# A change to a kernel

A Trainium2 kernel in Tile. Each change is traced through the code before it is run; then its result is given, and at the end why.

## The inputs

From the reference program:

~~~python
D_MODEL = 1024
BATCH = 1
SEQ = 1024
DEPTH = 1
DEC_BATCH = 8
DEC_SEQ = 8
PAST_LEN = 4096
PAGE_SIZE = 128
N_HEADS = 16
N_KV_HEADS = 4
HEAD_DIM = 64
Q_PER_KV = N_HEADS // N_KV_HEADS
ATTN_WIDTH = N_HEADS * HEAD_DIM
KV_WIDTH = N_KV_HEADS * HEAD_DIM
WINDOW = 128
BLOCK = 128
SSM_WIDTH = D_MODEL // 2
SSM_GROUP = 16
SSM_GROUPS = SSM_WIDTH // SSM_GROUP
SSM_STATE = 64
DT_MIN = 1e-3
DT_MAX = 1e-1
D_FF = 2816
IN_WIDTH = ATTN_WIDTH + 2 * KV_WIDTH + SSM_WIDTH + 2 * D_MODEL
SPLIT_POINTS = (
    ATTN_WIDTH,
    ATTN_WIDTH + KV_WIDTH,
    ATTN_WIDTH + 2 * KV_WIDTH,
    ATTN_WIDTH + 2 * KV_WIDTH + SSM_WIDTH,
    ATTN_WIDTH + 2 * KV_WIDTH + SSM_WIDTH + D_MODEL,
)
RMS_EPS = 1e-6
NEG_BIG = -1e30
kernel_name = 'hybrid_swa_sink_s5_macaron_step'
~~~

The reference program's inputs, by name, type and shape:

~~~text
x_prompt: float32 [1, 1024, 1024]
x_sample: float32 [8, 8, 1024]
cache_k_win: float32 [1, 8, 128, 4, 64]
cache_v_win: float32 [1, 8, 128, 4, 64]
state_ssm_re: float32 [1, 8, 32, 64]
state_ssm_im: float32 [1, 8, 32, 64]
ffn_a_norm: float32 [1, 1024]
ffn_a_gate: float32 [1, 1024, 2816]
ffn_a_up: float32 [1, 1024, 2816]
ffn_a_down: float32 [1, 2816, 1024]
mix_norm: float32 [1, 1024]
w_in: float32 [1, 1024, 4096]
attn_sinks: float32 [1, 16]
ssm_lambda_re: float32 [1, 32, 64]
ssm_lambda_im: float32 [1, 32, 64]
ssm_log_dt: float32 [1, 32]
ssm_b_re: float32 [1, 32, 64, 16]
ssm_b_im: float32 [1, 32, 64, 16]
ssm_c_re: float32 [1, 32, 16, 64]
ssm_c_im: float32 [1, 32, 16, 64]
ssm_d: float32 [1, 512]
glu_a: float32 [1, 512, 1024]
glu_b: float32 [1, 512, 1024]
w_out: float32 [1, 1024, 1024]
ffn_b_norm: float32 [1, 1024]
ffn_b_gate: float32 [1, 1024, 2816]
ffn_b_up: float32 [1, 1024, 2816]
ffn_b_down: float32 [1, 2816, 1024]
final_norm: float32 [1024]
~~~

## The kernel

This version passes the check below. Parts that the changes do not touch are left out, as marked.

~~~python
import math
from contextlib import ExitStack
import concourse.bass as bass
import concourse.tile as tile
from concourse import mybir
F32 = mybir.dt.float32
F32R = mybir.dt.float32r
AF = mybir.ActivationFunctionType
# ... lines 9 to 15 stand in the diff
NG = 32
PI2 = 2.0 * math.pi
C14 = round(PI2 * 2 ** 14) / 2 ** 14
MAG = 1.5 * 2 ** 23
# ... lines 20 to 26 left out
C_ID, C_SW, C_IO, C_SG, C_NS, C_PM, C_N1 = 0, 128, 256, 384, 385, 386, 388
M_P, M_SC, M_SN, M_SEL, C_N2 = 0, 384, 512, 1024, 1088
NEG = -8e30
def constants():
    import numpy as np
    p = np.arange(128)
    c1 = np.zeros((128, C_N1), np.float32)
# ... lines 34 to 51 left out
    return c1, c2
class Kern:
    def __init__(s, ctx, tc, a, o):
        s.ctx, s.tc, s.nc, s.a, s.o = ctx, tc, tc.nc, a, o
        E = ctx.enter_context
        s.cst = E(tc.tile_pool(name="cst", bufs=1))
        s.per = E(tc.tile_pool(name="per", bufs=1))
# ... lines 59 to 64 stand in the diff
        s.np, s.poprate = 0.0, 1.0
        s.rate = 0.0
        s.acc = 0.0
    def bank(s, tag, name):
        return s.psum.tile([128, 512], F32, tag=tag, bufs={"d": 3, "a": 2, "b": 2, "m": 1}[tag], name=name)
    def B(s, shape, name, dt=F32R):
        return s.per.tile(shape, dt, tag="B", bufs=NB, name=name)
    def t(s, name, n=408):
        return s.per.tile([128, n], F32, tag="t", bufs=6, name=name)
    def sm(s, shape, name, dt=F32):
        return s.per.tile(shape, dt, tag="s", bufs=5, name=name)
    def small(s, shape, name, bufs=1):
        return s.per.tile(shape, F32, tag="sm_" + name, bufs=bufs, name=name)
    def dr(s, shape, name):
        return s.dram.tile(shape, F32, name=name)
# ... lines 80 to 91 stand in the diff
    def pop(s, n=1):
        for _ in range(n):
            if s.pending:
                s.pending.pop(0)()
    def flush(s):
        while s.pending:
            s.pending.pop(0)()
    def tiles_of(s, c):
        n = CH[c][1]
        return [(i, min(128, n - i * 128)) for i in range((n + 127) // 128)]
    def consts(s):
        nc = s.nc
        s.c1 = s.cst.tile([128, C_N1], F32, name="c1")
        nc.scalar.dma_start(s.c1[:, C_ID:C_ID + 128], s.a["c1"][:, C_ID:C_ID + 128])
        one = s.cst.tile([128, 1], F32, name="one")
        nc.vector.memset(one, 0.0)
        nc.scalar.activation(one, one, AF.Silu)
        s.id = s.c1[:, C_ID:C_ID + 128]
        s.sgn = s.c1[:, C_SG:C_SG + 1]
        s.gains = s.cst.tile([128, 4, KC], F32, name="gains")
        for i, n in enumerate(("ffn_a_norm", "mix_norm", "ffn_b_norm", "final_norm")):
# ... lines 113 to 129 stand in the diff
        for i, m in s.tiles_of(c):
            s.nc.tensor.transpose(ps[:, i * 128:i * 128 + m], r[:m, i:i + 1].to_broadcast([m, 128]), s.id[:m, :m])
# ... lines 132 to 229 stand in the diff
        if m == 0:
            s.sq[c] = s.t(f"sqsum{ph}_{c}")
            nc.scalar.activation(s.sq[c][:, :n], s.x[m][:, o:o + n], AF.Square)
            return
        t = s.t(f"sqt{ph}_{c}_{m}")
        nc.scalar.activation(t[:, :n], s.x[m][:, o:o + n], AF.Square)
        s.sq_flush()
        s.sqp = c, n, t
    def sq_flush(s):
        if s.sqp:
# ... lines 240 to 246 stand in the diff
        def one():
            ps = s.bank("m", f"ssp{ph}_{c}")
            for i, m in s.tiles_of(c):
                nc.tensor.matmul(ps[:m, i:i + 1], sq[:, i * 128:i * 128 + m], s.ones, start=True, stop=True)
            ms = s.small([128, 3], "ms", 2)
            for i, m in s.tiles_of(c):
                if m < 128:
                    nc.vector.memset(ms[:, i:i + 1], 1.0)
                nc.vector.tensor_scalar(ms[:m, i:i + 1], ps[:m, i:i + 1], 1.0 / D, 1e-6, op0=OP.mult, op1=OP.add)
            st["r"] = s.rstd_of(c, ms, ph)
        def two():
            st["rbc"] = s.spread(c, st["r"], ph)
        def h(k):
# ... lines 260 to 333 stand in the diff
            s.makeh(c)
    def d_unit(s, ph, js, last=None):
        nc = s.nc
        stt = {}
        class U:
            st = stt
            def load(u):
                st = u.st
                for j in js:
# ... lines 343 to 352 stand in the diff
                o, n = CH[c]
                u.n = getattr(u, "n", 0) + 1
# ... lines 355 to 361 stand in the diff
                    order = [(0, 0), (0, 1), (1, 0), (1, 1), (0, 2), (1, 2)] + [(m, c) for m in range(2, KC) for c in range(3)]
                    for i, (m, c) in enumerate(order):
                        yield from u.one(m, c)
                        if i % 2:
                            yield
                    return
                for c in range(3):
                    for m in range(KC):
                        yield from u.one(m, c)
                        s.sq_add(c, m, last[0])
                        yield
                    s.sq_flush()
                    s.pending += s.norm_steps(c, *last)
        return U()
    def last_unit(s, ph, js):
        nc = s.nc
        V, A, TE = nc.vector, nc.scalar, nc.tensor
        u = s.d_unit(ph, js)
        st = u.st
        xt, rs = {}, {}
        def main():
# ... lines 383 to 394 left out
            for i in range(9):
# ... lines 396 to 399 left out
                two = s.small([128, 2], "ssq2", 2)
# ... lines 401 to 413 left out
        def rstd(i, m, two):
            ms, rs[i] = s.small([128, 1], "msf", 2), s.small([128, 1], "rf", 2)
            V.tensor_add(ms[:m], two[:m, 0:1], two[:m, 1:2])
            V.tensor_scalar(ms[:m], ms[:m], 1.0 / D, 1e-6, op0=OP.mult, op1=OP.add)
            nc.gpsimd.tensor_tensor(rs[i][:m], ms[:m], s.mhalf[:m, 0:1], op=OP.pow)
# ... lines 419 to 426 left out
        u.main = main
        return u
    def ssm_setup(s):
        nc, a = s.nc, s.a
        V, A = nc.vector, nc.scalar
# ... lines 432 to 435 left out
        free = list(range(34))
        def P():
# ... lines 438 to 462 left out
        ps = s.bank("m", "lamT")
# ... lines 464 to 476 left out
        for _ in range(4):
            yield
        V.scalar_tensor_tensor(c, ldt, ECORR, p0, op0=OP.mult, op1=OP.mult)
# ... lines 480 to 483 left out
        p1 = P()
        nc.gpsimd.tensor_tensor(p1, e, ld, op=OP.pow)
# ... lines 486 to 497 left out
        hf, z, s2, c2, sn, cs = P(), P(), P(), P(), P(), P()
        V.tensor_scalar(hf, r, 0.5, None, op0=OP.mult)
# ... lines 500 to 506 left out
        V.scalar_tensor_tensor(s2, s2, 1.0, hf, op0=OP.add, op1=OP.mult)
        V.tensor_scalar(c2, c2, 1.0, None, op0=OP.add)
        V.scalar_tensor_tensor(sn, s2, 2.0, c2, op0=OP.mult, op1=OP.mult)
# ... lines 510 to 512 left out
        V.tensor_scalar(t8, ang, 8.0, None, op0=OP.mult)
        p8, q8 = turns(t8)
        yield
        V.tensor_scalar(rhi, p8, M14, None, op0=OP.add)
        V.tensor_scalar(rhi, rhi, M14, None, op0=OP.subtract)
# ... lines 518 to 520 left out
        V.scalar_tensor_tensor(c, ld, ECORR, p1, op0=OP.mult, op1=OP.mult)
# ... lines 522 to 535 left out
        den, rd, nr, fr, fi, t1, t2 = hf, z, s2, c2, sn, cs, ang
# ... lines 537 to 541 left out
        V.tensor_scalar(nr, ar, 1.0, None, op0=OP.subtract)
# ... lines 543 to 553 left out
        def bc(x, n):
            return x.unsqueeze(1).to_broadcast([128, n, 32])
# ... lines 556 to 569 left out
        sg, ns = s.sgn, s.c1[:, C_NS:C_NS + 1]
        V.tensor_copy(s.keep[:, 1, :], AR[:, 8, :])
        V.tensor_scalar(s.keep[:, 2, :], AI[:, 8, :], sg, None, op0=OP.mult)
        V.tensor_scalar(EI, EI, sg, None, op0=OP.mult)
        V.tensor_scalar(AR, AR, ns, None, op0=OP.mult)
# ... lines 575 to 577 left out
        for q in range(8):
# ... lines 579 to 591 left out
            S, W = s.sm([128, 4, 8, 16], f"S{q}"), s.sm([128, 4, 8, 16], f"W{q}")
# ... lines 593 to 607 left out
            C, W = s.sm([128, 4, 9, 16], f"C{q}"), s.sm([128, 4, 9, 16], f"W2{q}")
# ... lines 609 to 668 left out
        s.U = []
# ... lines 670 to 690 left out
        ps = s.bank("m", "h0T")
# ... lines 692 to 699 left out
    def tab_load(s, i):
        g, n = s.batches[i]
        t1, t2, t3 = (s.B([128, n, w], f"tab{x}_{i}", F32) for x, w in ((1, 320), (2, 256), (3, 256)))
# ... lines 703 to 705 left out
    def ssm_core(s):
        nc = s.nc
        V, A = nc.vector, nc.scalar
        s.yd = s.dr([128, NG, 136], "yd")
        batches, tabs, load = s.batches, s.tabs, s.tab_load
        st = {}
        def u(g):
            return s.U[g // 8][:, g % 8, :]
        def front(i):
            g, n = batches[i]
            t1, _, t3 = tabs[i]
# ... lines 717 to 736 left out
            p1, p2 = s.sm([128, n, 137], f"p1_{i}"), s.sm([128, n, 128], f"p2_{i}")
# ... lines 738 to 744 left out
        def back(i):
            g, n = batches[i]
            t1, t2, _ = tabs[i]
            p1, p2 = st[i]
# ... lines 749 to 759 left out
        for _ in range(10):
# ... lines 761 to 775 left out
        V = nc.vector
        f = s.fend
        ps = s.bank("m", "endp")
# ... lines 779 to 794 left out
        ps = s.bank("m", "ends_p")
# ... lines 796 to 803 left out
    def u_unit(s, ms):
        nc = s.nc
        st = {}
        class U:
            def load(u):
                for m in ms:
                    s.wtile(s.a["w_in"][0, :, 1536 + m * 128:1664 + m * 128], f"wu{m}", st, m)
            def prep(u):
                for m in ms:
                    s.wsplit(st, m, [128, KC, 128], f"wu{m}")
# ... lines 814 to 820 stand in the diff
                            nc.sync.dma_start(s.xd[k], s.x[k])
                    for m in ms:
                        ps = s.bank("d", f"psu_{m}_{c}")
                        yield from s.mm3(ps[:, :n], s.hops(st[m], c))
                        if c == 0:
                            ur[m] = s.B([128, 8, 136], f"ur{m}", F32)
                        dst = ur[m].rearrange("p s b -> p b s")
                        np_ = n if c < 2 else 256
                        nc.scalar.activation(dst[:, 8 + o // 8:8 + (o + np_) // 8, :], ps[:, :np_].rearrange("p (b s) -> p b s", s=8), AF.Copy)
# ... lines 830 to 840 left out
    def kv_unit(s):
        nc = s.nc
        st = {}
        class U:
            def load(u):
                for q in range(4):
                    r = s.B([128, 2, 512], f"rkv{q}", F32)
                    nc.sync.dma_start(r, s.a["w_in"][0, q * 256:(q + 1) * 256, 1024:1536].rearrange("(k p) f -> p k f", p=128))
                    st[q] = r
            def prep(u):
                for q in range(4):
                    s.wsplit(st, q, [128, 2, 512], f"wkv{q}")
                    yield
            def main(u):
# ... lines 855 to 868 left out
                for j, n in enumerate(("cache_k_win", "cache_v_win")):
                    nc.sync.dma_start(s.o[4 + j][0, :, 0:120], s.a[n][0, :, 8:128])
        return U()
    def col_unit(s, col, name, evac, end=None):
        st = {}
        class U:
            def load(u):
                s.wtile(s.a["w_in"][0, :, col:col + 128], name, st, 0)
            def prep(u):
# ... lines 878 to 884 stand in the diff
                    yield
                if end:
                    end()
        return U()
# ... lines 889 to 895 left out
    def ga_unit(s, f):
        def evac(c, o, n, ps):
            A = s.nc.scalar
# ... lines 899 to 903 left out
    def q_unit(s, f):
        g, pair = divmod(f, 2)
        def evac(c, o, n, ps):
            A, V = s.nc.scalar, s.nc.vector
            if c == 0:
                s.Q[f] = s.B([128, D], f"qe{f}"), s.B([128, D], f"qo{f}")
            E, O = s.Q[f]
# ... lines 911 to 952 left out
    def attn_period(s, g):
        nc = s.nc
        V, A, TE = nc.vector, nc.scalar, nc.tensor
# ... lines 956 to 964 left out
        for i in range(8):
            sm = s.B([128, 4, 256], f"sm{g}_{i}", F32)
            mx, nm, es, sm4 = (s.small([128, 4], n, 3) for n in ("mx", "nm", "es", "sum4"))
# ... lines 968 to 1023 left out
    def attn_late(s, g, i, sm):
        nc = s.nc
        V, A, TE = nc.vector, nc.scalar, nc.tensor
# ... lines 1027 to 1065 left out
        for _ in range(3):
# ... lines 1067 to 1086 left out
    def attn_sample(s):
        nc, a = s.nc, s.a
        V, A, TE = nc.vector, nc.scalar, nc.tensor
        kn, kc = s.kn, s.kc
        vn, KN = kn[0:64, 512:768], kn[:, 768:1024].rearrange("p (g k) -> p g k", g=4)
        KT, P, PT, Z = {}, {}, {}, {}
        at = s.sm([128, 8, 8, 8], "sat")
# ... lines 1094 to 1101 left out
        def score(b):
# ... lines 1103 to 1108 left out
            mx, mn, nm, es, sm1 = (s.small([128, 1], n, 3) for n in ("smx", "smn", "snm", "ses", "ssum"))
# ... lines 1110 to 1115 left out
        def norm(b):
            p, sm1, es = P[b]
# ... lines 1118 to 1142 left out
        ps = s.bank("b", "knT")
# ... lines 1144 to 1173 left out
    def y_split(s):
        s.yh, s.yl = [], []
        for k in range(4):
            y = s.yr[k].rearrange("p t b -> p b t")
            hi, lo = s.B([128, T], f"yh{k}"), s.B([128, T], f"yl{k}")
# ... lines 1179 to 1185 left out
    def glu_unit(s, m):
        nc = s.nc
        V, A = nc.vector, nc.scalar
        st = {}
        class U:
            def load(u):
                r = s.B([128, 2, 4, 128], f"rglu{m}", F32)
                for i, n in enumerate(("glu_a", "glu_b")):
                    nc.sync.dma_start(r[:, i], s.a[n][0, :, m * 128:(m + 1) * 128].rearrange("(k p) f -> p k f", p=128))
                st[0] = r
                st["ts"], st["m1"] = s.B([128, T], f"tsl{m}", F32), s.B([128, T], f"m1l{m}", F32)
                nc.sync.dma_start(st["ts"], s.tsd[m])
                nc.sync.dma_start(st["m1"], s.m1d[m])
            def prep(u):
                s.wsplit(st, 0, [128, 2, 4, 128], f"wglu{m}")
                g3 = st["m1"][:, D:T].rearrange("p (b t) -> p b t", t=8)
                V.scalar_tensor_tensor(g3, g3, 1.0, s.sat[:, :, m, :], op0=OP.add, op1=OP.mult)
# ... lines 1203 to 1209 stand in the diff
                        yield from s.mm3(ps[:, :n], [(wh[:, i, k, :], wl[:, i, k, :], s.yh[k][:, o:o + n], s.yl[k][:, o:o + n]) for k in range(4)], 6)
                        if i:
                            A.activation(r[:, :n], ps[:, :n], AF.Tanh, scale=0.5)
                        yield
# ... lines 1214 to 1225 stand in the diff
        class U:
            def load(u):
                for m in ms:
                    s.wtile(s.a["w_out"][0, :, m * 128:(m + 1) * 128], f"wo{m}", st, m)
            def prep(u):
                for m in ms:
# ... lines 1232 to 1248 stand in the diff
        while s.np >= 1.0:
            s.np -= 1.0
            s.pop()
        if s.side is not None:
            s.acc += s.rate
            while s.acc >= 1.0:
                s.acc -= 1.0
                if next(s.side, "end") == "end":
                    s.side = None
                    break
    def drain_side(s):
        if s.side is not None:
# ... lines 1261 to 1288 stand in the diff
            if hasattr(u, "end"):
# ... lines 1290 to 1303 stand in the diff
        main = u.main
        def run():
            before()
            yield from main()
        u.main = run
    if after:
        u.end = after
    return u
# ... lines 1312 to 1321 stand in the diff
    s.makeh = makeh
    def side(gen, rate):
        def f():
            s.drain_side()
# ... lines 1326 to 1340 stand in the diff
    gs = [s.gs_unit(m) for m in range(KC)]
    units += gs[:3]
    q = [s.q_unit(f) for f in range(KC)]
    ga = [s.ga_unit(f) for f in range(KC)]
# ... lines 1345 to 1348 left out
    at(q[0], before=attn_begin)
    units += q[:2]
    for g in range(4):
        def period(g=g):
# ... lines 1353 to 1360 left out
            yield from s.y_split()
        blk = [ga[2 * g], ga[2 * g + 1]] + (q[2 * g + 2:2 * g + 4] if g < 3 else gs[3:])
        at(blk[0], before=side(period, 0.8 if g < 3 else 1.3))
        units += blk
    def merge_begin():
        s.drain_side()
    glu = [s.glu_unit(m) for m in range(KC)]
    at(glu[0], before=merge_begin)
# ... lines 1369 to 1391 stand in the diff
        'ssm_lambda_re', 'ssm_lambda_im', 'ssm_log_dt', 'ssm_b_re', 'ssm_b_im', 'ssm_c_re', 'ssm_c_im',
        'ssm_d', 'glu_a', 'glu_b', 'w_out', 'ffn_b_norm', 'ffn_b_gate', 'ffn_b_up', 'ffn_b_down', 'final_norm']
_OUTS = [(1, 1024, 1024), (8, 8, 1024), (1, 1, 128, 4, 64), (1, 1, 128, 4, 64), (1, 8, 128, 4, 64), (1, 8, 128, 4, 64),
         (1, 1, 32, 64), (1, 1, 32, 64), (1, 8, 32, 64), (1, 8, 32, 64)]
def kernel(**inputs):
    import numpy as _np
    import concourse.bacc as _bacc
    from concourse.bass_utils import run_bass_kernel_spmd as _run
    nc = _bacc.Bacc("TRN2", target_bir_lowering=False, num_devices=1)
    c1, c2 = constants()
# ... lines 1402 to 1406 left out
    for i, shape in enumerate(_OUTS):
        outs.append(nc.dram_tensor(f"out_{i}_dram", shape, F32, kind="ExternalOutput").ap())
# ... lines 1409 to 1412 left out
~~~

## The check

Each version is built for the chip and then run in the instruction-level simulator with its race detector on. The run must end, and the outputs must be finite and agree with the reference within bounds. A version can fail by a data race, a semaphore race, a deadlock, NaN or inf, wrong values, a read of memory that it has not written, or a refusal by the build. The simulator fills memory that was never written with NaN and refuses most reads of bytes that still belong to an earlier tile. Tile gives a tile its slot at its first write; tiles of one tag take their slots in the order in which the code first writes them, while other ready work may be reordered; a deadlock over slots is found when the kernel is built. The race detector takes semaphore waits and drains, with what follows from them, as order. Queue order serves between TensorE's matmuls and transposes, except in the row-tile case below; on another engine it does not order a compute instruction's write after an earlier compute instruction's read, whatever the distance. It also counts as data races, when nothing orders them, two engines on one PSUM bank and 32-partition quadrant, reads included; two matmuls from different row tiles of one tiling mode into one bank and quadrant; and two Pool instructions in which different Q7 cores both read or both write the same 16 partitions, the cores being counted from each operand's start partition. A wait on an engine's compute instruction covers its earlier compute instructions. Most reads of SBUF or PSUM bytes last written under another tensor's name are refused, padding included.

## Change 1, to the kernel above

~~~diff
--- before.py
+++ after.py
@@ -9,7 +9,10 @@
 OP = mybir.AluOpType
 D = 1024
 KC = 8
-CH = ((0, 384), (384, 384), (768, 320))
+QC = 272
+HC = 2 * QC
+CH = {0: (0, 384), 1: (384, 384), 2: (768, 320), 10: (0, QC), 11: (QC, QC), 12: (2 * QC, QC), 13: (3 * QC, QC)}
+CP, CQ = (0, 1, 2), (10, 11, 12, 13)
 NFF = 22
 T = 1088
 NB = 43
@@ -59,6 +62,7 @@
         s.psum = E(tc.tile_pool(name="psum", bufs=1, space=bass.MemoryType.PSUM))
         s.dram = E(tc.tile_pool(name="dram", bufs=1, space=bass.MemoryType.DRAM))
         E(tc.manual_schedule())
+        s.hh, s.hl = {}, {}
         s.pending = []
         s.sq, s.sqp = {}, None
         s.side = None
@@ -80,12 +84,12 @@
     def split(s, raw, hi, lo, eng=None):
         s.nc.scalar.activation(hi, raw, AF.Copy)
         (eng or s.nc.vector).tensor_sub(lo, raw, hi.bitcast(F32))
-    def mm3(s, ps, ops, every=8):
+    def mm3(s, ps, ops, every=8, more=False):
         n = 3 * len(ops)
         i = 0
         for wh, wl, xh, xl in ops:
             for w, x in ((wh, xh), (wh, xl), (wl, xh)):
-                s.nc.tensor.matmul(ps, w, x, start=i == 0, stop=i == n - 1)
+                s.nc.tensor.matmul(ps, w, x, start=i == 0 and not more, stop=i == n - 1, skip_group_check=more)
                 i += 1
                 if i % every == 0 and i < n:
                     yield
@@ -113,17 +117,13 @@
             g = s.a[n] if n == "final_norm" else s.a[n][0]
             with nc.allow_non_contiguous_dma(reason="one gain per feature"):
                 nc.gpsimd.dma_start(s.gains[:, i, :], g.rearrange("(k p) -> p k", p=128))
-        s.mhalf = s.cst.tile([128, 3], F32, name="mhalf")
+        s.mhalf = s.cst.tile([128, 5], F32, name="mhalf")
         nc.vector.memset(s.mhalf, -0.5)
         s.ones = s.cst.tile([128, 1], F32, name="ones")
         nc.vector.memset(s.ones, 1.0)
-        s.x = [s.B([128, T], f"x{k}", F32) for k in range(KC)]
-    def htiles(s, ph):
-        s.hh = [s.B([128, T], f"hh{k}_{ph}") for k in range(KC)]
-        s.hl = [s.B([128, T], f"hl{k}_{ph}") for k in range(KC)]
     def rstd_of(s, c, ms, ph):
         r = s.small([128, 3], "rstd", 2)
-        s.nc.gpsimd.tensor_tensor(r, ms, s.mhalf, op=OP.pow)
+        s.nc.gpsimd.tensor_tensor(r, ms, s.mhalf[:, 0:3], op=OP.pow)
         return r
     def spread(s, c, r, ph):
         ps = s.bank("m", f"rbc{ph}_{c}")
@@ -132,98 +132,160 @@
         return ps
     def h_of(s, c, k, rbc, g, eng=None):
         o, n = CH[c]
+        if k not in s.hh:
+            s.hh[k], s.hl[k] = s.B([128, T], f"hh{k}"), s.B([128, T], f"hl{k}")
         t = s.t(f"hraw{g}_{c}_{k}")
         s.nc.vector.scalar_tensor_tensor(t[:, :n], s.x[k][:, o:o + n], s.gains[:, g, k:k + 1], rbc[:, :n], op0=OP.mult, op1=OP.mult)
         s.split(t[:, :n], s.hh[k][:, o:o + n], s.hl[k][:, o:o + n], eng or s.nc.gpsimd)
-    def load_x(s, c):
-        nc = s.nc
-        for i in range(3 * c, 3 * c + 3):
+    def hsplit(s, sub, op, raw, eng):
+        hi, lo = s.B([128, 4, QC], f"{op}h{sub}"), s.B([128, 4, QC], f"{op}l{sub}")
+        s.split(raw, hi, lo, eng)
+        s.hop[sub, op] = hi, lo
+    def hop_steps(s, sub, R):
+        V, P = s.nc.vector, s.nc.gpsimd
+        t = {}
+        def sum(n, a, b, into, eng):
+            def f():
+                x = s.B([128, 4, QC], f"{n}raw{sub}", F32) if into is None else R[into]
+                eng.tensor_sub(x, get(a), get(b))
+                t[n] = x
+            return f
+        def get(k):
+            return t[k] if k in t else R[k]
+        def h(n, k, eng=V):
+            return lambda: s.hsplit(sub, n, get(k), eng)
+        return [h("b11", (0, 0)), sum("t1", (1, 0), (0, 0), None, V), sum("t2", (1, 1), "t1", None, V), h("t2", "t2"), h("t1", "t1"),
+                sum("t3", (1, 1), (1, 0), (1, 0), P), h("b21", (0, 1)), h("t3", "t3"), sum("t4", (0, 1), "t2", (0, 1), P),
+                h("b22", (1, 1)), h("t4", "t4")]
+    def need_op(s, sub, op):
+        while (sub, op) not in s.hop:
+            s.pop()
+        return s.hop[sub, op]
+    def quarters(s, sub):
+        return {(e, i): s.B([128, 4, QC], f"raw{e}{i}_{sub}", F32) for e in range(2) for i in range(2)}
+    def normed(s, c):
+        sub, e = divmod(c - 10, 2)
+        o = CH[c][0]
+        if e == 0:
+            s.R = s.quarters(sub)
+        R = s.R
+        def raw(k, rbc):
+            s.nc.vector.scalar_tensor_tensor(R[e, k // 4][:, k % 4, :], s.x[k][:, o:o + QC], s.gains[:, 2, k:k + 1], rbc[:, :QC], op0=OP.mult, op1=OP.mult)
+        s.pending += s.norm_steps(c, "o", 2, raw)
+        if e:
+            s.pending += s.hop_steps(sub, R)
+            if sub:
+                def spill():
+                    s.x_spill()
+                    s.x = {}
+                s.pending.append(spill)
+    def start(s, g):
+        nc = s.nc
+        V, A, TE = nc.vector, nc.scalar, nc.tensor
+        xt = {}
+        def load(i):
             m = 128 if i < 8 else 64
             t = s.B([128, D], f"xt{i}", F32)
             src = s.a["x_prompt"][0, i * 128:(i + 1) * 128, :] if i < 8 else s.a["x_sample"].rearrange("b t d -> (b t) d")
             nc.sync.dma_start(t[:m], src)
-            s.xt.append((t, m))
-    def start_first(s, prep):
-        nc = s.nc
-        V, A = nc.vector, nc.scalar
-        n = CH[0][1]
-        g = s.gains[:, 0]
-        ssq = s.small([128, 2, 3], "ssq", 2)
-        ps = [s.bank(t, f"xtr0_{k}") for k, t in enumerate("aabbmddd")]
+            xt[i] = t, m
+        for i in range(5):
+            load(i)
+        g.load()
+        for i in range(5, 9):
+            load(i)
+        nc.sync.dma_start(s.c1[:, C_SW:], s.a["c1"][:, C_SW:])
+        X = {(sub, q): s.B([128, 2, HC], f"x{sub}_{q}", F32) for sub in range(2) for q in range(4)}
+        rb = s.B([128, T], "rb", F32)
+        ssq = [s.small([128, 2, 5], f"ssq{i}") for i in range(2)]
+        ms = [s.small([128, 5], f"msx{i}") for i in range(2)]
+        rs = [s.small([128, 5], f"rsx{i}") for i in range(2)]
+        V.memset(ssq[1], 0.5)
         def stats(i):
-            t, _ = s.xt[i]
-            j1, j2 = s.sm([128, 512], f"junk0_{i}"), s.sm([128, 512], f"junka0_{i}")
-            V.scalar_tensor_tensor(j1, t[:, 0:512], 1.0, t[:, 0:512], op0=OP.mult, op1=OP.mult, accum_out=ssq[:, 0, i:i + 1])
-            A.activation(j2, t[:, 512:1024], AF.Square, accum_out=ssq[:, 1, i:i + 1])
-        def xc(k):
+            t, m = xt[i]
+            q, n = divmod(i, 5)
+            j1, j2 = s.sm([128, 512], f"junk{i}"), s.sm([128, 512], f"junka{i}")
+            V.scalar_tensor_tensor(j1[:m], t[:m, 0:512], 1.0, t[:m, 0:512], op0=OP.mult, op1=OP.mult, accum_out=ssq[q][:m, 0, n:n + 1])
+            A.activation(j2[:m], t[:m, 512:1024], AF.Square, accum_out=ssq[q][:m, 1, n:n + 1])
+        def rstd(q):
+            V.tensor_add(ms[q], ssq[q][:, 0, :], ssq[q][:, 1, :])
+            V.tensor_scalar(ms[q], ms[q], 1.0 / D, 1e-6, op0=OP.mult, op1=OP.add)
+            nc.gpsimd.tensor_tensor(rs[q], ms[q], s.mhalf, op=OP.pow)
+        def bc(ps, c, i):
+            q, n = divmod(i, 5)
+            m = xt[i][1]
+            TE.transpose(ps[:, c:c + m], rs[q][:m, n:n + 1].to_broadcast([m, 128]), s.id[:m, :m])
+        def tr(ps, c, i, k):
+            t, m = xt[i]
+            TE.transpose(ps[:, c:c + m], t[:m, k * 128:(k + 1) * 128], s.id[:m, :m])
+        def copy(k, out, ps):
             if k % 2:
-                V.tensor_copy(s.x[k][:, :n], ps[k][:, :n])
+                V.tensor_copy(out, ps)
             else:
-                A.activation(s.x[k][:, :n], ps[k][:, :n], AF.Copy)
-        def h(k):
-            A.activation(s.hh[k][:, :n], s.x[k][:, :n], AF.Copy, scale=g[:, k:k + 1])
-            V.scalar_tensor_tensor(s.hl[k][:, :n], s.x[k][:, :n], g[:, k:k + 1], s.hh[k][:, :n].bitcast(F32), op0=OP.mult, op1=OP.subtract)
-        for i in range(3):
+                A.activation(out, ps, AF.Copy)
+        def raw(sub, R, k, e=None):
+            o = sub * HC
+            for e in range(2):
+                V.scalar_tensor_tensor(R[e, k // 4][:, k % 4, :], X[sub, k // 2][:, k % 2, e * QC:(e + 1) * QC], s.gains[:, 0, k:k + 1],
+                                       rb[:, o + e * QC:o + (e + 1) * QC], op0=OP.mult, op1=OP.mult)
+        def spill(sub, q):
+            nc.sync.dma_start(s.xd[2 * q:2 * q + 2, :, sub * HC:(sub + 1) * HC].rearrange("k p t -> p k t"), X[sub, q])
+        ps = [s.bank(t, f"xtr0_{k}") for k, t in enumerate("aabbdddm")]
+        for i in range(4):
             for k in range(KC):
-                nc.tensor.transpose(ps[k][:, i * 128:(i + 1) * 128], s.xt[i][0][:, k * 128:(k + 1) * 128], s.id)
-        for i in range(3):
+                tr(ps[k], i * 128, i, k)
             stats(i)
-        ms = s.small([128, 3], "ms", 2)
-        V.tensor_add(ms, ssq[:, 0, :], ssq[:, 1, :])
-        V.tensor_scalar(ms, ms, 1.0 / D, 1e-6, op0=OP.mult, op1=OP.add)
-        rs = s.rstd_of(0, ms, "s")
-        for k in range(0, KC, 2):
-            xc(k)
-            xc(k + 1)
-            h(k)
-            if k == 0:
-                next(prep)
-            h(k + 1)
+        stats(4)
+        rstd(0)
+        for k in range(KC):
+            copy(k, X[0, k // 2][:, k % 2, 0:512], ps[k])
+        p4 = [s.bank(t, f"xtr4_{h}") for h, t in enumerate("aa")]
+        for h in range(2):
+            for k in range(4):
+                tr(p4[h], k * 128, 4, 4 * h + k)
+        rp = [s.bank("b", f"rbp{i}") for i in range(2)]
+        for i in range(4):
+            bc(rp[0], i * 128, i)
+        bc(rp[1], 0, 4)
+        A.activation(rb[:, 0:512], rp[0], AF.Copy)
+        A.activation(rb[:, 512:640], rp[1][:, 0:128], AF.Copy)
+        for k in range(KC):
+            x = p4[k // 4][:, (k % 4) * 128:(k % 4) * 128 + 128]
+            copy(k, X[0, k // 2][:, k % 2, 512:HC], x[:, 0:32])
+            copy(k, X[1, k // 2][:, k % 2, 0:96], x[:, 32:128])
+        prep = g.prep()
         next(prep)
-        s.hready = 1
-        def spread():
-            rb = s.spread(0, rs, "s")
-            s.rbc0 = s.sm([128, n], "rbc0")
-            A.activation(s.rbc0, rb[:, :n], AF.Copy)
-        return [spread], [lambda: next(prep)] * 2
-    def start_steps(s, c):
-        nc = s.nc
-        V, A = nc.vector, nc.scalar
-        o, n = CH[c]
-        st = {}
-        def stats(i, m):
-            if "ssq" not in st:
-                st["ssq"] = s.small([128, 2, 3], "ssq", 2)
-                if n < 384:
-                    V.memset(st["ssq"], 0.5)
-            t, _ = s.xt[3 * c + i]
-            x, y = t[:m, 0:512], t[:m, 512:1024]
-            j1, j2 = s.sm([128, 512], f"junk{c}_{i}"), s.sm([128, 512], f"junka{c}_{i}")
-            A.activation(j2[:m], y, AF.Square, accum_out=st["ssq"][:m, 1, i:i + 1])
-            V.scalar_tensor_tensor(j1[:m], x, 1.0, x, op0=OP.mult, op1=OP.mult, accum_out=st["ssq"][:m, 0, i:i + 1])
-        def rstd():
-            ms = s.small([128, 3], "ms", 2)
-            V.tensor_add(ms, st["ssq"][:, 0, :], st["ssq"][:, 1, :])
-            V.tensor_scalar(ms, ms, 1.0 / D, 1e-6, op0=OP.mult, op1=OP.add)
-            st["r"] = s.rstd_of(c, ms, "s")
-        def tr(k):
-            ps = s.bank("d", f"xtr{c}_{k}")
-            for i, m in s.tiles_of(c):
-                t, _ = s.xt[3 * c + i]
-                nc.tensor.transpose(ps[:, i * 128:i * 128 + m], t[:m, k * 128:(k + 1) * 128], s.id[:m, :m])
-            A.activation(s.x[k][:, o:o + n], ps[:, :n], AF.Copy)
-        def spread():
-            st["rbc"] = s.spread(c, st["r"], "s")
-        def h(k):
-            s.h_of(c, k, st["rbc"], 0)
-            if k == KC - 1:
-                s.hready = c + 1
-        S = [lambda i=i, m=m: stats(i, m) for i, m in s.tiles_of(c)] + [rstd]
-        Tr = [lambda k=k: tr(k) for k in range(KC)]
-        out = []
-        for i in range(KC):
-            out += S[i:i + 1] + Tr[i:i + 1]
-        return out + [spread] + [lambda k=k: h(k) for k in range(KC)]
+        R = s.quarters(0)
+        for k in range(KC):
+            raw(0, R, k)
+        st = s.hop_steps(0, R)
+        for f in st:
+            f()
+            next(prep, None)
+        for _ in prep:
+            pass
+        for q in range(4):
+            spill(0, q)
+        def tr1(k):
+            b = s.bank("b", f"xtr1_{k}")
+            for i in range(5, 9):
+                tr(b, (i - 5) * 128, i, k)
+            copy(k, X[1, k // 2][:, k % 2, 96:HC], b[:, 0:448])
+        def bc1():
+            b = s.bank("m", "rbp2")
+            for i in range(5, 9):
+                bc(b, (i - 5) * 128, i)
+            A.activation(rb[:, 640:T], b[:, 0:448], AF.Copy)
+        R1 = {}
+        s.pending += [lambda i=i: stats(i) for i in range(5, 9)] + [lambda: rstd(1)] + [lambda k=k: tr1(k) for k in range(4)]
+        s.pending += [bc1, lambda: R1.update(s.quarters(1))]
+        for k in range(KC):
+            if k >= 4:
+                s.pending.append(lambda k=k: tr1(k))
+            s.pending.append(lambda k=k: raw(1, R1, k) if k < 4 else None)
+        s.pending += [lambda k=k: raw(1, R1, k) for k in range(4, KC)]
+        s.pending += [lambda q=q: spill(1, q) for q in range(4)]
+        s.pending += s.hop_steps(1, R1)
     def sq_add(s, c, m, ph):
         nc = s.nc
         o, n = CH[c]
@@ -240,7 +302,7 @@
             c, n, t = s.sqp
             s.nc.vector.tensor_add(s.sq[c][:, :n], s.sq[c][:, :n], t[:, :n])
             s.sqp = None
-    def norm_steps(s, c, ph, g):
+    def norm_steps(s, c, ph, g, raw=None):
         nc = s.nc
         st = {}
         sq = s.sq[c]
@@ -260,74 +322,172 @@
             s.h_of(c, k, st["rbc"], g)
             if k == KC - 1:
                 s.hready = c + 1
-        return [lambda: None] * 3 + [one] + [lambda: None] * 2 + [two] + [lambda k=k: h(k) for k in range(KC)]
+        pre = [lambda: None] * 3 + [one] + [lambda: None] * 2 + [two]
+        if raw:
+            return pre + [lambda k=k: raw(k, st["rbc"]) for k in range(KC)]
+        return pre + [lambda k=k: h(k) for k in range(KC)]
     def wtile(s, src, name, st, key):
         r = s.B([128, KC, 128], "r" + name, F32)
         s.nc.sync.dma_start(r, src.rearrange("(k p) f -> p k f", p=128))
         st[key] = r
-    def wsplit(s, st, key, shape, name):
+    def wsplit(s, st, key, shape, name, eng=None):
         hi, lo = s.B(shape, name + "h"), s.B(shape, name + "l")
-        s.split(st[key], hi, lo)
+        s.split(st[key], hi, lo, eng)
         st[key] = hi, lo
     def hops(s, w, c, w2=None):
         o, n = CH[c]
         h, l = w
         return [(h[:, k, :], l[:, k, :], s.hh[k][:, o:o + n], s.hl[k][:, o:o + n]) for k in range(KC)]
-    def gu_unit(s, ph, j):
-        nc = s.nc
-        st = {}
+    def g_stage(s, ph):
+        nc = s.nc
+        V, A, P = nc.vector, nc.scalar, nc.gpsimd
+        units = [[(j, h)] for h in range(2) for j in range(2)] + [[(j, 0), (j, 1)] for j in range(2, NFF - 2)]
+        units += [[(j, h)] for h in range(2) for j in range(NFF - 2, NFF)]
+        N = len(units)
+        raw, ops, st, hid = {}, {}, {}, {}
+        LEAD = 3
+        steps = []
+        for n in range(N):
+            steps += [("P1", n)] + ([("D", n - 1)] if n else []) + [(k, n) for k in ("P6", "P5", "P27")]
+        steps.append(("D", N - 1))
+        made = {"P1": ("a11",), "D": ("a22", "s4"), "P6": ("s2",), "P5": ("s1",), "P27": ("s3", "a12")}
+        def load(n):
+            if n >= N:
+                return
+            j = units[n][0][0]
+            st_ = {}
+            for w in ("gate", "up"):
+                s.wtile(s.a[f"ffn_{ph}_{w}"][0, :, j * 128:(j + 1) * 128], f"{w}{ph}{j}_{n}", st_, w)
+            raw[n] = st_["gate"], st_["up"]
+        def sums(kind, n):
+            g, u = raw[n][:2]
+            if kind == "P6":
+                s1 = s.sm([128, 4, 128], f"s1{ph}{n}")
+                P.tensor_add(s1, u[:, 0:4], u[:, 4:8])
+                P.tensor_sub(u[:, 0:4], g[:, 0:4], u[:, 0:4])
+                P.tensor_sub(g[:, 0:4], s1, g[:, 0:4])
+                raw[n] = g, u, s1
+            if kind == "D":
+                P.tensor_sub(g[:, 4:8], g[:, 4:8], g[:, 0:4])
+        def source(name, n):
+            g, u = raw[n][:2]
+            return {"a11": g[:, 0:4], "s2": g[:, 0:4], "a12": g[:, 4:8], "s4": g[:, 4:8], "s3": u[:, 0:4], "a22": u[:, 4:8],
+                    "s1": raw[n][2] if len(raw[n]) > 2 else None}[name]
+        def tasks(i):
+            out = []
+            if i + 1 < len(steps):
+                kind, n = steps[i + 1]
+                if kind in ("P6", "D"):
+                    out.append(lambda: sums(kind, n))
+            if 0 <= i < len(steps):
+                k2, n2 = steps[i]
+                for name in made[k2]:
+                    def hi(name=name, n=n2):
+                        w = s.B([128, 2, 4, 128], f"{name}{ph}{n}")
+                        A.activation(w[:, 0], source(name, n), AF.Copy)
+                        ops[n, name] = w
+                    def lo(name=name, n=n2):
+                        w = ops[n, name]
+                        V.tensor_sub(w[:, 1], source(name, n), w[:, 0].bitcast(F32))
+                    out += [hi, lo]
+            return out
+        def prod(ps, n, a, sub, b, more):
+            w = ops[n, a]
+            bh, bl = s.need_op(sub, b)
+            yield from s.mm3(ps[:, :QC], [(w[:, 0, k, :], w[:, 1, k, :], bh[:, k, :], bl[:, k, :]) for k in range(4)], 6, more)
+        def half(j, sub):
+            if j not in hid:
+                hid[j] = s.B([128, T], f"hid{ph}{j}", F32)
+            o = sub * HC
+            return hid[j][:, o:o + QC], hid[j][:, o + QC:o + HC]
+        def p1(n, e):
+            j, sub = units[n][e]
+            x = s.bank("ab"[n % 2], f"X{ph}{j}_{sub}")
+            h1, h2 = half(j, sub)
+            st[n, e] = d = {"X": x, "h1": h1, "h2": h2}
+            yield from prod(x, n, "a11", sub, "b11", False)
+            A.activation(h1, x[:, :QC], AF.Copy)
+            yield
+        def p6(n, e):
+            j, sub = units[n][e]
+            d = st[n, e]
+            yield from prod(d["X"], n, "s2", sub, "t2", True)
+            d["u"] = s.t(f"u{ph}{j}_{sub}")[:, :QC]
+            A.activation(d["u"], d["X"][:, :QC], AF.Copy)
+            yield
+        def p5(n, e):
+            j, sub = units[n][e]
+            d = st[n, e]
+            d["V"] = s.bank("d", f"V{ph}{j}_{sub}")
+            yield from prod(d["V"], n, "s1", sub, "t1", False)
+            yield
+        def p2(n, e):
+            j, sub = units[n][e]
+            d = st[n, e]
+            y = s.bank("d", f"Y{ph}{j}_{sub}")
+            yield from prod(y, n, "a12", sub, "b21", False)
+            V.tensor_add(d["h1"], d["h1"], y[:, :QC])
+            A.activation(d["h1"], d["h1"], AF.Silu)
+            yield
+        def p7(n, e):
+            j, sub = units[n][e]
+            d = st[n, e]
+            yield from prod(d["X"], n, "s3", sub, "t3", True)
+            A.activation(d["h2"], d["V"][:, :QC], AF.Copy)
+            V.tensor_add(d["h2"], d["h2"], d["X"][:, :QC])
+            yield
+        def p4(n, e):
+            j, sub = units[n][e]
+            d = st[n, e]
+            yield from prod(d["X"], n, "a22", sub, "t4", True)
+            V.tensor_mul(d["h1"], d["h1"], d["X"][:, :QC])
+            yield
+        def p3(n, e):
+            j, sub = units[n][e]
+            d = st[n, e]
+            yield from prod(d["V"], n, "s4", sub, "b22", True)
+            V.tensor_add(d["u"], d["u"], d["V"][:, :QC])
+            A.activation(d["u"], d["u"], AF.Silu)
+            P.tensor_mul(d["h2"], d["h2"], d["u"])
+            o = sub * HC
+            nc.sync.dma_start(s.hd[j, :, o:o + HC], hid[j][:, o:o + HC])
+            yield
         class U:
+            long = True
             def load(u):
-                for w in ("gate", "up"):
-                    s.wtile(s.a[f"ffn_{ph}_{w}"][0, :, j * 128:(j + 1) * 128], f"{w}{ph}{j}", st, w)
+                load(0)
             def prep(u):
-                for w in ("gate", "up"):
-                    s.wsplit(st, w, [128, KC, 128], f"{w}{ph}{j}")
-                    yield
-            def chunk(u, c):
-                o, n = CH[c]
-                if c == 0:
-                    s.hid[j] = s.B([128, T], f"hidh{ph}{j}"), s.B([128, T], f"hidl{ph}{j}")
-                hi, lo = s.hid[j]
-                pg = s.bank("a", f"psg{ph}{j}_{c}")
-                yield from s.mm3(pg[:, :n], s.hops(st["gate"], c))
-                sg = s.t(f"sg{ph}{j}_{c}")
-                raw = ph == "a" and c == 0 and j < 2
-                if raw:
-                    nc.vector.tensor_mul(sg[:, :n], pg[:, :n], s.rbc0)
-                    pg = sg
-                nc.scalar.activation(sg[:, :n], pg[:, :n], AF.Silu)
-                yield
-                pu = s.bank("b", f"psu{ph}{j}_{c}")
-                yield from s.mm3(pu[:, :n], s.hops(st["up"], c))
-                if raw:
-                    nc.vector.tensor_mul(sg[:, :n], sg[:, :n], s.rbc0)
-                nc.vector.tensor_mul(sg[:, :n], sg[:, :n], pu[:, :n])
-                s.split(sg[:, :n], hi[:, o:o + n], lo[:, o:o + n])
-                yield
+                for i in range(-1, LEAD):
+                    for f in tasks(i):
+                        f()
+                        yield
             def main(u):
-                for c in range(3):
-                    if j == 0:
-                        s.need_h(c)
-                    yield from u.chunk(c)
-        return U()
-    def gu_pair(s, ph, j0, before=None):
-        us = [s.gu_unit(ph, j0), s.gu_unit(ph, j0 + 1)]
-        class U:
-            pair = us
-            def load(u):
-                for v in us:
-                    v.load()
-            def prep(u):
-                for v in us:
-                    yield from v.prep()
-            def main(u):
-                for c in range(3):
-                    s.need_h(c)
-                    for v in us:
-                        yield from v.chunk(c)
-                    if ph == "a" and c == 0:
-                        s.pending += [lambda k=k: s.h_of(0, k, s.rbc0, 0) for k in range(KC)]
+                s.hop_live = True
+                for i, (kind, n) in enumerate(steps):
+                    if kind == "P1":
+                        load(n + 1)
+                    es = range(len(units[n]))
+                    if kind in ("P1", "P6", "P5"):
+                        parts = [{"P1": p1, "P6": p6, "P5": p5}[kind](n, e) for e in es]
+                    elif kind == "P27":
+                        parts = [p2(n, 0), p7(n, 0)] + ([p7(n, 1), p2(n, 1)] if len(es) > 1 else [])
+                    else:
+                        parts = [f(n, e) for e in es for f in (p4, p3)]
+                    fs = tasks(i + LEAD)
+                    total = 2 * len(parts)
+                    done = 0
+                    for p in parts:
+                        for _ in p:
+                            done += 1
+                            while fs and len(fs) > (total - done) * 2:
+                                fs.pop(0)()
+                            if fs:
+                                fs.pop(0)()
+                            yield "open" if n >= N - 1 else None
+                    for f in fs:
+                        f()
+                s.hop = {}
+        s.hop = {}
         return U()
     def need_h(s, c):
         if s.hready < c + 1:
@@ -343,10 +503,18 @@
                     r = s.B([128, D], f"rdown{ph}{j}", F32)
                     nc.sync.dma_start(r, s.a[f"ffn_{ph}_down"][0, j * 128:(j + 1) * 128, :])
                     st[j] = r
+                    r = s.B([128, T], f"rhid{ph}{j}", F32)
+                    nc.sync.dma_start(r, s.hd[j])
+                    s.hid[j] = r
             def prep(u):
                 st = u.st
+                eng = s.nc.gpsimd if ph == "a" else s.nc.vector
                 for j in js:
-                    s.wsplit(st, j, [128, D], f"dn{ph}{j}")
+                    hi, lo = s.B([128, T], f"hidh{ph}{j}"), s.B([128, T], f"hidl{ph}{j}")
+                    s.split(s.hid[j], hi, lo, eng)
+                    s.hid[j] = hi, lo
+                    yield
+                    s.wsplit(st, j, [128, D], f"dn{ph}{j}", eng)
                     yield
             def one(u, m, c):
                 st = u.st
@@ -355,7 +523,7 @@
                 ps = s.bank("ddadb"[u.n % 5], f"psd{ph}{js[0]}_{m}_{c}")
                 yield from s.mm3(ps[:, :n], [(st[j][0][:, m * 128:(m + 1) * 128], st[j][1][:, m * 128:(m + 1) * 128],
                                               s.hid[j][0][:, o:o + n], s.hid[j][1][:, o:o + n]) for j in js])
-                xs = s.x[m][:, o:o + n]
+                xs = s.need_x(m)[:, o:o + n]
                 nc.vector.scalar_tensor_tensor(xs, ps[:, :n], 0.5, xs, op0=OP.mult, op1=OP.add)
             def main(u):
                 if last is None:
@@ -814,7 +982,7 @@
                     yield
             def main(u):
                 ur = {}
-                for c, (o, n) in enumerate(CH):
+                for c, (o, n) in ((c, CH[c]) for c in CP):
                     s.need_h(c)
                     if ms[-1] == 3:
                         for k in range(3 * c, min(3 * c + 3, KC)):
@@ -878,7 +1046,7 @@
                 s.wsplit(st, 0, [128, KC, 128], name)
                 yield
             def main(u):
-                for c, (o, n) in enumerate(CH):
+                for c, (o, n) in ((c, CH[c]) for c in CP):
                     ps = s.bank("d", f"ps{name}_{c}")
                     yield from s.mm3(ps[:, :n], s.hops(st[0], c))
                     evac(c, o, n, ps)
@@ -1203,7 +1371,11 @@
                 yield
             def main(u):
                 wh, wl = st[0]
-                for c, (o, n) in enumerate(CH):
+                if m % 2 == 0:
+                    for i in range(2):
+                        s.mh[i, m // 2] = tuple(s.B([128, 2, HC], f"m{p}{i}_{m}") for p in "hl")
+                for c in CQ:
+                    o, n = CH[c]
                     pb, pa = s.bank("b", f"glb{m}_{c}"), s.bank("a", f"gla{m}_{c}")
                     r = s.t(f"glr{m}_{c}")
                     for i, ps in ((1, pb), (0, pa)):
@@ -1214,12 +1386,25 @@
                     V.scalar_tensor_tensor(r[:, :n], r[:, :n], 1.0, pa[:, :n], op0=OP.add, op1=OP.mult)
                     V.scalar_tensor_tensor(r[:, :n], st["ts"][:, o:o + n], 1.0, r[:, :n], op0=OP.add, op1=OP.mult)
                     V.scalar_tensor_tensor(r[:, :n], r[:, :n], 0.5, st["m1"][:, o:o + n], op0=OP.mult, op1=OP.add)
-                    s.split(r[:, :n], s.hh[m][:, o:o + n], s.hl[m][:, o:o + n])
+                    s.split(r[:, :n], *s.merged(m, c))
         return U()
+    def merged(s, m, c):
+        o = (c - 10) % 2 * QC
+        return [t[:, m % 2, o:o + QC] for t in s.mh[(c - 10) // 2, m // 2]]
     def x_reload(s):
-        s.x = [s.B([128, T], f"xr{k}", F32) for k in range(KC)]
         for k in range(KC):
-            s.nc.sync.dma_start(s.x[k], s.xd[k])
+            s.x_load(k)
+    def x_load(s, k):
+        s.x[k] = s.B([128, T], f"xr{k}", F32)
+        s.nc.sync.dma_start(s.x[k], s.xd[k])
+    def need_x(s, k):
+        for i in range(min(k + 4, KC)):
+            if i not in s.x:
+                s.x_load(i)
+        return s.x[k]
+    def x_spill(s):
+        for k in range(KC):
+            s.nc.sync.dma_start(s.xd[k], s.x[k])
     def wo_unit(s, ms, last=None):
         nc = s.nc
         st = {}
@@ -1232,17 +1417,19 @@
                     s.wsplit(st, m, [128, KC, 128], f"wo{m}")
                     yield
             def main(u):
-                for c, (o, n) in enumerate(CH):
+                for c in CQ:
+                    o, n = CH[c]
                     for m in ms:
                         ps = s.bank("d", f"pso{m}_{c}")
-                        yield from s.mm3(ps[:, :n], s.hops(st[m], c))
+                        wh, wl = st[m]
+                        yield from s.mm3(ps[:, :n], [(wh[:, k, :], wl[:, k, :], *s.merged(k, c)) for k in range(KC)])
                         xs = s.x[m][:, o:o + n]
                         nc.vector.scalar_tensor_tensor(xs, ps[:, :n], 0.5, xs, op0=OP.mult, op1=OP.add)
                         s.sq_add(c, m, "o")
                         yield
                     s.sq_flush()
                     if last:
-                        s.pending += s.norm_steps(c, *last)
+                        last(c)
         return U()
     def tick(s):
         s.np += s.poprate
@@ -1261,28 +1448,27 @@
             for _ in s.side:
                 pass
             s.side = None
-    def run_units(s, units, late=0):
+    def run_units(s, units):
         units = list(units)
         N = len(units)
-        if not late:
-            units[0].load()
-            units[1].load()
-        if not late:
-            for _ in units[0].prep():
-                pass
+        loaded = set()
+        def load(i):
+            if i < N and i not in loaded:
+                loaded.add(i)
+                units[i].load()
         for i, u in enumerate(units):
-            if i + 2 < N and not (late and i == 0):
-                units[i + 2].load()
-            p = units[i + 1].prep() if i + 1 < N else iter(())
-            for step, _ in enumerate(u.main()):
-                if late and i == 0:
-                    if step == late:
-                        units[1].load()
-                        units[2].load()
-                    if step >= late + 4:
+            free = not getattr(u, "long", False)
+            p = None
+            for step, tok in enumerate(u.main()):
+                free = free or tok == "open"
+                if free:
+                    if p is None:
+                        load(i + 1)
+                        if not getattr(u, "long", False):
+                            load(i + 2)
+                        p = units[i + 1].prep() if i + 1 < N else iter(())
+                    elif step >= 2:
                         next(p, None)
-                elif step >= 2:
-                    next(p, None)
                 s.tick()
             for _ in p:
                 pass
@@ -1290,14 +1476,11 @@
                 u.end()
     def ffn_units(s, ph, last):
         s.hid = {}
-        out = [s.gu_pair(ph, 0), s.d_unit(ph, (0, 1))]
-        for j in range(2, NFF - 6, 2):
-            out += [s.gu_unit(ph, j), s.gu_unit(ph, j + 1), s.d_unit(ph, (j, j + 1))]
-        out += [s.gu_unit(ph, j) for j in range(NFF - 6, NFF - 3)]
-        out.append(s.d_unit(ph, tuple(range(NFF - 6, NFF - 3))))
-        out += [s.gu_unit(ph, j) for j in range(NFF - 3, NFF)]
-        js = tuple(range(NFF - 3, NFF))
-        out.append(s.d_unit(ph, js, last) if last else s.last_unit(ph, js))
+        cuts = (0, 2, 5, 8, 11, 14, 17, 19, 22)
+        out = [s.g_stage(ph)]
+        js = [tuple(range(a, b)) for a, b in zip(cuts, cuts[1:])]
+        out += [s.d_unit(ph, j) for j in js[:-1]]
+        out.append(s.d_unit(ph, js[-1], last) if last else s.last_unit(ph, js[-1]))
         return out
 def at(u, before=None, after=None):
     if before:
@@ -1312,10 +1495,11 @@
 def body(ctx, tc, a, o):
     s = Kern(ctx, tc, a, o)
     s.consts()
-    s.htiles("a")
     s.ud, s.xd, s.kvd = s.dr([512, 8, 136], "ud"), s.dr([KC, 128, T], "xd"), s.dr([T, 512], "kvd")
     s.tsd, s.m1d = s.dr([KC, 128, T], "tsd"), s.dr([KC, 128, T], "m1d")
+    s.hd = s.dr([NFF, 128, T], "hd")
     s.hready = 0
+    s.x, s.mh = {}, {}
     def makeh(c):
         while s.hready < c + 1:
             s.pop()
@@ -1326,15 +1510,12 @@
             s.side, s.rate, s.acc = gen(), rate, 0.0
         return f
     units = s.ffn_units("a", ("f", 1))
-    at(units[1], before=side(s.ssm_setup, 0.55))
+    at(units[1], before=side(s.ssm_setup, 1.6))
     def mix_begin():
         s.hready = 0
         s.poprate = 0.75
         s.drain_side()
     at(units[-1], before=mix_begin)
-    def start_done():
-        s.poprate = 1.0
-    at(units[1], after=start_done)
     def mix_first():
         s.poprate = 2.0
     units += [at(s.u_unit((0, 1)), before=mix_first), s.u_unit((2, 3)), at(s.kv_unit(), before=side(s.ssm_core, 1.1))]
@@ -1369,23 +1550,10 @@
     at(glu[6], before=s.x_reload)
     units += glu
     units += [s.wo_unit((m,)) for m in range(5)]
-    def ffnb_begin():
-        s.hready = 0
-    units.append(at(s.wo_unit((5, 6, 7), ("o", 2)), before=ffnb_begin))
+    units.append(s.wo_unit((5, 6, 7), s.normed))
     units += s.ffn_units("b", None)
-    s.xt = []
-    s.load_x(0)
-    units[0].pair[0].load()
-    s.load_x(1)
-    units[0].pair[1].load()
-    s.load_x(2)
-    tc.nc.sync.dma_start(s.c1[:, C_SW:], a["c1"][:, C_SW:])
-    prep = units[0].prep()
-    first, rest = s.start_first(prep)
-    one = s.start_steps(1)
-    s.pending += first + one[:3] + rest[:1] + one[3:8] + rest[1:] + one[8:] + s.start_steps(2)
-    s.poprate = 2.0
-    s.run_units(units, late=24)
+    s.start(units[0])
+    s.run_units(units)
     s.flush()
 _INS = ['x_prompt', 'x_sample', 'cache_k_win', 'cache_v_win', 'state_ssm_re', 'state_ssm_im',
         'ffn_a_norm', 'ffn_a_gate', 'ffn_a_up', 'ffn_a_down', 'mix_norm', 'w_in', 'attn_sinks',
~~~

### Trace

**Step 1. Hunks in order.**
- CH becomes a dict with quarter chunks 10 to 13 (272 wide). CP and CQ list the chunk sets.
- `s.hh, s.hl` become dicts filled lazily in `h_of`. `mm3` gains `more`.
- `mhalf` grows to 5 columns, and the eager x/h tiles go.
- New `hsplit`, `hop_steps`, `need_op`, `quarters`, `normed` use tag B tiles [128,4,272].
- `start` replaces `load_x`, `start_first`, `start_steps`. It uses banks a, b, d, m, tag B tiles X and rb, and small tags ssq0/1, msx, rsx.
- `norm_steps` takes `raw`. `wsplit` takes `eng`.
- `g_stage` replaces `gu_unit`/`gu_pair`: a seven-product block scheme writing DRAM `hd`.
- `d_unit` reloads hid from `hd`, splits it, and takes x through `need_x`.
- `u_unit`, `col_unit` loop over CP. `glu_unit`, `wo_unit` loop over CQ and use `s.mh`.
- `run_units`, `ffn_units`, `body` are reordered.

**Step 2. Shapes and slots of tag B.** A [128,4,272] fp32 tile is 4352 bytes, [128,2,544] is 4352, and the old [128,1088] is 4352. The slot size does not grow. The new small tiles add a few hundred bytes at most; the full total cannot be formed from the printed lines.

**Step 3. Does `start` fill what it reads?** `ps[k]` gets four 128-column transposes, and all 512 columns are copied. Tile 4 fills `p4[h]` with 4×128; 32 columns finish X[0] (512 to 544) and 96 begin X[1]. `tr1` adds 128·3+64 = 448, and 96+448 = 544. `rb` gets 0:512, 512:640 and 640:1088. `V.memset(ssq[1], 0.5)` covers the missing 64 rows and the fifth column. Banks "aabbdddm" match bufs 2, 2, 3, 1. Closed.

**Step 4. Does tag B run out of its 43 slots?** The writes before `s.quarters(0)` are 9 xt, 2 weights, 8 X and 1 rb. xt0 to 4 have had their last read, which leaves 15. R adds 4, the first hop set at most 16, the weight operands 3: 38.

At unit 2, where sub 1 is first needed, there are 14 hops, 4 R, 4 raw weights, about 5 operands and 2 hid, so 29. Running `hop_steps` by hand, the count climbs to about 39. Steady state is 28 hops, 4 raw, 6 or 7 operands and 2 or 3 hid: 40 to 42. It is tight, but it fits by this count.

**Step 5. PSUM slots in `g_stage`.** X of unit n uses `"ab"[n % 2]`, two slots. P1(n+2) comes after D(n), which follows P1(n+1), so the slots are back. Tag d holds V0, V1, Y0, then Y1. Y0's last reader, `V.tensor_add(d["h1"], d["h1"], y[:, :QC])`, is emitted before Y1's first write, so one of three slots frees. No cycle appears.

**Step 6. Is the accumulation across products sound?** P1 starts the group in X with `start=i == 0 and not more`. P6, P7 and P4 pass `more=True`, so they add where the written bit is set. The PSUM page of the Trainium skill allows a synchronised read of a partial sum in the middle of a group, and ScalarE/VectorE accesses leave the bits alone. No other group starts in that bank meanwhile. Tile orders the reads against the matmuls.

**Step 7. The algebra.** With A11, A12 as gate halves, A21, A22 as up halves, and R[e,i] as column half e, row half i:
- S1 = A21+A22, S2 = S1−A11, S3 = A11−A21, S4 = A12−S2.
- T1 = B12−B11, T2 = B22−T1, T3 = B22−B12, T4 = B21−T2.
- Gate left = A11·B11+A12·B21. Up left = X after P1+P6+P7+P4. Up right = P1+P6+P7+P5. Gate right = P1+P6+P5+P3.

The code's sums give these. It needs `a11` to be the untouched A11.

**Step 8. When is `a11` taken, against the in-place sums?** `source` gives `"a11": g[:, 0:4]` and `"s2": g[:, 0:4]`, the same bytes. `sums("P6", n)` overwrites them: `P.tensor_sub(g[:, 0:4], s1, g[:, 0:4])`. So `a11` must be made before `sums("P6", n)`.

`tasks(i)` first appends the sums of `steps[i + 1]`, and only then the operands of `steps[i]`.

Middle trip, n = 2: the steps are index 9 P1(2), 10 D(1), 11 P6(2). `a11` of 2 is made in tasks(9), and the sums of P6(2) come in tasks(10). The order is right, because D(n−1) stands between. D's own sums in tasks(9) touch unit 1's `g[:, 4:8]`, whose `a12` was made in tasks(8). That is right too.

First trip, n = 0: `([("D", n - 1)] if n else [])` is empty, so steps are 0 P1(0), 1 P6(0), 2 P5(0), 3 P27(0). tasks(−1) sees `steps[1 - 1]` = P1 and is empty. tasks(0) sees `steps[1]` = ("P6", 0), appends `sums("P6", 0)`, and after it the hi and lo of `a11`.

`prep` runs `for f in tasks(i): f()` in that order, so the first `next(prep)` in `start` performs the sums. The next call copies `g[:, 0:4]`, by now S2, into `a11`. Tile's dependency tracking preserves this program order: the Copy reads after Pool's write.

The last trip has P1(N−1), D(N−2), P6(N−1), so it has the spacer.

**Step 9. What follows from it.** Unit 0 is `[(0, 0)]`: hidden tile 0, columns 0 to 543. P1 there computes S2·B11 instead of A11·B11. All four results contain P1, so gate and up for 128 hidden features over 544 tokens are wrong by (S2−A11)·B11, of the same size as the values themselves. `hd[0]` carries this into the down product. The same happens in phase "b", whose `prep` is the same code. Everything stays finite. One of 22 hidden tiles is wrong for half of the tokens; a check that the three-product split was built for should not absorb that.

**Step 10. Remaining places.**
- `need_x` loads from `xd` after `spill`, or after `x_spill` in phase b. The `spill` entry sits behind the hop steps, and ticks of the long unit drain it before the d units run.
- `s.hop` is cleared at the end of phase a's main, before the phase b entries are made.
- `s.mh[i, m // 2]` is created at even m and filled by m and m+1, for chunks 10 to 13, before `wo_unit` reads.
- `run_units` sets `p` in every unit: long units yield "open" at the last n.
- `mhalf[:, 0:3]` matches the three-column `ms`. `last_unit` reads column 0 of `mhalf`, still present.
- Pool operands are SBUF only: `sums`, the `t3` and `t4` sums of `hop_steps` and the `h2` product, among others, never name PSUM.

**Step 11. Weighing.** The slot count of step 4 is close, so a slot deadlock at build is possible but not shown. The overwritten `a11` of unit 0 is certain on every schedule, since program order fixes it. No race, unwritten read or illegal operand turned up. The forecast is a completed run with finite values that disagree with the reference.

Verdict before the run: it gives wrong values (chance of passing: 4 in 100).

### Result

The version deadlocked.

~~~text
DeadlockException: Deadlock detected!
Tile t1l1_17106 (needed by I-17108, InstTensorTensor from kernel.py::86) is waiting for a slot of tag 'B' of pool 'per' (bufs=43); all of that tag's slots are held by b11h0_16781, b11h1_17077, b11l0_16782, b11l1_17078, b21h0_16832, b21l0_16833, b22h0_16861, b22l0_16862, hidb0_16942, hidb1_17068, raw01_1_16803, raw10_1_16804, raw11_1_16805, rdownb0_16471, rdownb1_16475, rgateb0_2_17063, rgateb1_1_16937, rhidb0_16473, rhidb1_16477, rupb0_2_17065, rupb1_1_16939, s3b1_17103, t1h0_16819, t1h1_17105, t1l0_16820, t1raw1_17081, t2h0_16815, t2h1_17093, t2l0_16816, t2l1_17094, t2raw1_17091, t3h0_16847,  [cut]
If the tiles on a line above must be live at the same time, raise bufs= for their tag or give some of them another tag.
  line 1577, in kernel: with tile.TileContext(nc) as tc, ExitStack() as ctx:
~~~

## Trying a fix

The message stops in phase b at `t1l1`, with 43 slots held. Printed are 32 names; the cut 11 are likely `t3l0`, `t4h0`, `t4l0` and eight x tiles. `rdownb0`, `rdownb1`, `rhidb0`, `rhidb1` carry numbers 16471 to 16477: the last `wo_unit` called `load(i + 2)` over the long `g_stage`. Their release needs a later unit, and `rhidb0` and `rhidb1` read `hd` before phase b writes it. The change also queued `spill` behind `hop_steps`, holding x until every sub-1 operand exists. Lifting only the loads leaves 39, and about five net operand slots still come. So the look-ahead must stop at a long unit, and the spill must precede the hops, as in `start`. Step 8's `a11` slip recurs for `a12` before the last `D`; operands must precede sums.

~~~diff
--- before.py
+++ after.py
@@ -174,5 +174,4 @@
         s.pending += s.norm_steps(c, "o", 2, raw)
         if e:
-            s.pending += s.hop_steps(sub, R)
             if sub:
                 def spill():
@@ -180,4 +179,5 @@
                     s.x = {}
                 s.pending.append(spill)
+            s.pending += s.hop_steps(sub, R)
     def start(s, g):
         nc = s.nc
@@ -376,8 +376,4 @@
         def tasks(i):
             out = []
-            if i + 1 < len(steps):
-                kind, n = steps[i + 1]
-                if kind in ("P6", "D"):
-                    out.append(lambda: sums(kind, n))
             if 0 <= i < len(steps):
                 k2, n2 = steps[i]
@@ -391,4 +387,8 @@
                         V.tensor_sub(w[:, 1], source(name, n), w[:, 0].bitcast(F32))
                     out += [hi, lo]
+            if i + 1 < len(steps):
+                kind, n = steps[i + 1]
+                if kind in ("P6", "D"):
+                    out.append(lambda: sums(kind, n))
             return out
         def prod(ps, n, a, sub, b, more):
@@ -1465,5 +1465,5 @@
                     if p is None:
                         load(i + 1)
-                        if not getattr(u, "long", False):
+                        if not any(getattr(v, "long", False) for v in units[i:i + 2]):
                             load(i + 2)
                         p = units[i + 1].prep() if i + 1 < N else iter(())
~~~

Four early loads and eight x tiles leave before the sub-1 operands, so about 31 slots are held where 43 were. The later peak is 28 hops, 2 hidden tiles, 4 raw weights and 6 or 7 operands, the state that phase a already passed. Reordered sums give `a11` and the last `a12` their untouched halves. Left-out lines of `last_unit`, a race behind the deadlock, or accuracy of the seven-product scheme remain as risks. Chance of passing: 76 in 100.

The patched version passed the check.

The run confirms the five hunks together; it was in the simulator, not on a chip. The patch cures the deadlock. No hunk was tested alone, so the need for the spill move stays a count. It gives up loading the first down tiles ahead of phase "b"'s `g_stage`. Those tiles are released by the `prep` of the first `d_unit`, which `run_units` steps while `g_stage`'s main is still running, once `n >= N - 1`. The x names were guessed.

## Why change 1 failed

Two rules decide the case. Tiles of one tag take slots in the order of their first writes, as the check states. A tile keeps its slot until its last use, so where `tc.manual_schedule` fixes the order, a reader that has to wait behind the writes that need the slot closes a cycle, if no other slot of the tag can come free.

Here the x tiles waited for a `spill` queued behind the hop steps, and the down tiles waited for a `prep` at the end of the long stage. Before the change neither could occur. `x_reload` brought x back once and nothing spilled it again, and each `d_unit` stood directly behind the short `gu_unit`s it used, so a look-ahead of two units passed no long stage.

The first run stopped too early to show two further faults. A sum in place must follow the last copy of its operand: `sums("P6", 0)` ran before `a11` of unit 0 was made, and `sums("D", N - 1)` before `a12` of the last unit. A load from DRAM takes what program order has written: Tile's tracking would keep `rhidb0` before phase "b"'s write of `hd`, and so preserve the wrong value. The passing run compares values with all of these mended.

On a chip. The build stops while the instructions are being ordered, so no program exists and nothing reaches a chip.

The trace in hindsight. Step 4 failed. It counted `start`, the early units of the stage and its steady state, then closed with "it fits by this count". The second occurrence, in phase "b", was never added up.

Step 10 saw the queue order, "`spill` entry sits behind the hop steps", and asked only whether it runs before the down units, not what the tiles hold meanwhile. `start` queues its `spill(1, q)` entries before `s.hop_steps(1, R1)`, which showed the contrast. Step 10 also passed `run_units` without running `load(i + 2)` for the last `wo_unit`, whose second successor is a `d_unit`. Doing so would also have shown the stale read of `s.hd[0]` and `s.hd[1]`, finite but wrong.

Steps 8 and 9 found a genuine fault in `a11`, which the build stopped too early to show. Step 8 stopped short at the tail: it checked P6(N−1) and called the spacer present, but `steps.append(("D", N - 1))` puts D(N−1) directly after P27(N−1), so `a12` of the last unit was overwritten too. The patched version appends the sums after the copies, which mends both ends.

To carry over. When one long unit runs twice in a kernel, count the shared tag's slots for each occurrence, including tiles loaded ahead past it and tiles whose last reader is queued behind the steps that need slots.
